# A change to a kernel

A Trainium2 kernel in raw Bass. Each change is traced through the code before it is run; then its result is given, and at the end why.

## The inputs

From the reference program:

~~~python
D_MODEL = 1024
BATCH = 1
SEQ = 256
DEPTH = 2
N_HEADS = 16
HEAD_DIM = D_MODEL // N_HEADS
N_KV_GROUPS = 4
HEADS_PER_GROUP = N_HEADS // N_KV_GROUPS
N_BRANCH = 3
CMP_LEN = 32
CMP_STRIDE = 16
CMP_HIDDEN = 4 * HEAD_DIM
SLC_LEN = 64
SLC_TOP_N = 16
WINDOW = 512
Q_BLOCK = 64
D_FF = 2816
CONV_WIDTH = 3
RMS_EPS = 1e-6
NEG_INF = -1e30
FORCE_SCORE = 1e30
GRID_W = 64
CTX_LEN = 256
N_MIXERS = 3
Q_BLOCK_2 = 128
ROPE_BASE = 10000.0
NORM_EPS = 1e-6
DIFF_DH = 64
DIFF_HEADS = D_MODEL // (2 * DIFF_DH)
GQA_DH = 128
GQA_HEADS = D_MODEL // GQA_DH
GQA_KV_HEADS = max(GQA_HEADS // 4, 1)
GQA_GROUP = GQA_HEADS // GQA_KV_HEADS
GLA_HEADS = 4
GLA_DK = D_MODEL // 2
GLA_DV = D_MODEL
GLA_DK_H = GLA_DK // GLA_HEADS
GLA_DV_H = GLA_DV // GLA_HEADS
GLA_GATE_RANK = 16
GLA_TAU = 16.0
GLA_CHUNK = 64
FFN_HIDDEN = ((8 * D_MODEL // 3 + 255) // 256) * 256
N_A = len(range(0, DEPTH, N_MIXERS))
N_B = len(range(1, DEPTH, N_MIXERS))
N_C = len(range(2, DEPTH, N_MIXERS))
def setup_inputs(seed=0):
    out = dict(first_inputs(seed))
    for name, value in second_inputs(seed + 1).items():
        if name != "x":
            out[name + "_2"] = value
    return out
def setup_inputs(seed=0):
    import zlib
    import numpy as np
    out = dict(_drawn_inputs(seed))
    spreads = {}
    factors = {'ada_b': 2.814,
     'kv_norm_g': 3.07,
     'kv_ada_b': 8.0,
     'cmp_pos': 3.199,
     'ada_b_2': 5.0,
     'norm1_g_2': 8.0,
     'norm2_g_2': 8.0,
     'diff_q_norm_2': 8.0,
     'diff_k_norm_2': 8.0,
     'diff_lambda_q1_2': 64.0,
     'diff_lambda_k1_2': 64.0,
     'diff_lambda_q2_2': 8.0,
     'diff_lambda_k2_2': 8.0,
     'diff_subln_2': 8.0,
     'gqa_q_norm_2': 8.0,
     'gqa_k_norm_2': 8.0}
    for name, (base, spread) in spreads.items():
        noise = np.random.default_rng([zlib.crc32(name.encode()), seed]).standard_normal(out[name].shape)
        drawn = base * np.exp(spread * noise) if base else spread * noise
        out[name] = jnp.asarray(drawn.astype(out[name].dtype))
    for name, factor in factors.items():
        out[name] = (out[name] * factor).astype(out[name].dtype)
    return out
~~~

## The kernel

This version passes the check below. Parts that the changes do not touch are left out, as marked.

~~~python
from contextlib import ExitStack, contextmanager
import concourse.bass as bass
import numpy as np
from concourse import mybir
F32 = mybir.dt.float32
F32R = mybir.dt.float32r
ALU = mybir.AluOpType
ACT = mybir.ActivationFunctionType
AX_X = mybir.AxisListType.X
P = 128
D = 1024
KC = D // P
# ... lines 13 to 15 left out
UNIT = 2048
WCOL = UNIT // KC
RING = 3
# ... lines 19 to 41 left out
    def done(self, ins, sem, label=None, by=1):
        ins.then_inc(sem, by)
        self.now[sem.name] = self.now.get(sem.name, 0) + by
        if label is not None:
            assert label not in self.marks, label
            self.marks[label] = self.now[sem.name]
    def at(self, label):
        return 1 if self.known is None else self.known[label]
def trace(nc, t, io, out, stop):
    ctx = ExitStack()
    with ctx:
# ... lines 53 to 57 left out
        w_hi = sb("w_hi", [P, RING, UNIT], F32R)
        w_lo = sb("w_lo", [P, RING, UNIT], F32R)
        ada = sb("ada", [P, ADA_RING, UNIT])
        xs = sb("xs", [P, 4, D])
        h_hi = sb("h_hi", [P, KC * 512], F32R)
        h_lo = sb("h_lo", [P, KC * 512], F32R)
        mid = sb("mid", [P, FC * 512])
# ... lines 65 to 70 left out
        modv = sb("modv", [P, 32, 16])
        modc = sb("modc", [P, 3, 16])
# ... lines 73 to 107 left out
        pe_s = sem("pe_s")
        dve_s = sem("dve_s")
        act_s = sem("act_s")
        pool_s = sem("pool_s")
# ... lines 112 to 155 left out
        def mv(s, j):
            return VECS.index(s["v0"] + j)
        def bias_col(p):
            v = VECS[p]
            if v < 9:
                return col_at["ada_b"] + v * KC
            if v < 11:
                return col_at["kv_ada_b"] + (v - 9) * KC
            if v < 20:
                return col_at["ada_b"] + (v - 2) * KC
            return col_at["ada_b_2"] + (v - 20) * KC
# ... lines 167 to 175 left out
        def norm_col(layer, sub, which):
            return col_at["norm_g"] + ((layer * 3 + sub) * 2 + which) * KC
        plan = [("prologue",)]
        N = dict(unit=0, vec=2, chunk=0, bstep=0, silu=0, step=[0, 0, 0])
        def add(kind, w_in, w_out, T, nvec, v0, g_pre, g_post, weight, steps, parts, bsteps, Td=None):
            hb, slots = (2048, 0) if len(subs) in (4, 5, 6) else (0, 0 if (Td or T) == 512 else 2048)
            s = dict(n=len(subs), kind=kind, Td=Td or T, hb=hb, slots=slots, A=1 if len(subs) == 4 else 0, xb=0 if T == 256 and len(subs) not in (3, 4) else 4, cs=(1, 0) if kind == "diff" else (0, 1),
                     ks=[3, 4, 5, 6, 7, 0, 1, 2] if kind == "diff" else list(range(KC)), w_in=w_in, w_out=w_out, T=T, v=N["vec"], nvec=nvec, v0=v0, dv=len(subs) in (0, 1, 2, 4, 6, 8), u=N["unit"], c=N["chunk"],
                     b=N["bstep"], sc=N["silu"], sb=list(N["step"]), g_pre=g_pre, g_post=g_post, weight=weight,
# ... lines 185 to 194 left out
        subs = []
        half, one = 0.5, 1.0
        add("ffn", io["ffn_w_in"][0, 0], io["ffn_w_out"][0, 0], 256, 5, 0, norm_col(0, 0, 0), norm_col(0, 0, 1), half, 11, 2, 11)
        add("conv", io["a_w_in"][0], io["a_w_out"][0], 256, 2, 3, norm_col(0, 1, 0), norm_col(0, 1, 1), one, 4, 3, 4)
        add("ffn", io["ffn_w_in"][0, 1], io["ffn_w_out"][0, 1], 256, 5, 6, norm_col(0, 2, 0), norm_col(0, 2, 1), half, 11, 2, 11)
        add("kv", io["kv_w"], None, 256, 0, 9, col_at["kv_norm_g"], None, one, 6, 1, 0)
        add("ffn", io["ffn_w_in"][1, 0], io["ffn_w_out"][1, 0], 256, 5, 11, norm_col(1, 0, 0), norm_col(1, 0, 1), half, 11, 2, 11)
        add("nsa", io["b_w_in"][0], io["b_w_out"][0], 256, 6, 14, norm_col(1, 1, 0), norm_col(1, 1, 1), one, 5, 1, 4)
        add("ffn", io["ffn_w_in"][1, 1], io["ffn_w_out"][1, 1], 256, 3, 17, norm_col(1, 2, 0), norm_col(1, 2, 1), half, 11, 2, 11)
        add("diff", io["diff_w_in_2"][0], io["diff_w_out_2"][0], 512, 0, 20, col_at["norm1_g_2"], None, one, 12, 1, 4)
        add("ffn", io["ffn_w_gu_2"][0], io["ffn_w_down_2"][0], 512, 3, 23, col_at["norm2_g_2"], None, one, 11, 2, 11)
        add("gqa", io["gqa_w_in_2"][0], io["gqa_w_out_2"][0], 512, 0, 26, col_at["norm1_g_2"] + KC, None, one, 6, 1, 4, Td=256)
        add("ffn", io["ffn_w_gu_2"][1], io["ffn_w_down_2"][1], 256, 1, 29, col_at["norm2_g_2"] + KC, None, one, 11, 2, 11)
        subs = subs[:stop]
# ... lines 209 to 265 left out
        class Wide:
            def __init__(w, s):
                w.diff = s["kind"] == "diff"
                w.dh = 64 if w.diff else 128
                w.hh = WCOL // w.dh
# ... lines 271 to 287 left out
            def nat(w, n):
                return mid[:, 8192 + n % 2 * D:8192 + n % 2 * D + w.tiles(n) * WCOL]
# ... lines 290 to 332 left out
        def h32(s, k, tt):
            o = D if tt and not s["A"] else 4 * D
            return mid[:, o + k * P:o + (k + 1) * P]
        def groups(s, tt):
            return ((0, 4), (4, 4)) if tt == 0 and not s["A"] else ((0, 1), (1, 1), (2, 2), (4, 2), (6, 2))
        def group_of(s, k, tt):
            return max(k0 for k0, n in groups(s, tt) if k0 <= k)
        def h32_group(s, k0, n, tt):
            o = D if tt and not s["A"] else 4 * D
            return mid[:, o + k0 * P:o + (k0 + n) * P].rearrange("p (k c) -> p k c", c=P)
        def h_group(buf, s, k0, n, tt):
            a = buf[:, s["hb"] + k0 * s["T"]:s["hb"] + (k0 + n) * s["T"]]
            return a.rearrange("p (k t) -> p k t", t=s["T"])[:, :, tt * P:(tt + 1) * P]
        def h32_pair(k):
            return mid[:, 6 * D + k * 256:6 * D + (k + 1) * 256].rearrange("p (t c) -> p t c", t=2)
        def xt(s, tt, k):
            return bank[(s["xb"] + 2 * tt + k // 4) % 8][:, k % 4 * P:(k % 4 + 1) * P]
# ... lines 350 to 352 left out
        def h_at(buf, s, k, tt, n=1):
            o = s["hb"] + k * s["T"] + tt * P
            return buf[:, o:o + n * P]
        def st(kind, tt, j):
            return norm_s[:, 4 * kind + tt, j:j + 1]
        def lo_mark(s, k, c=None):
            if s["T"] == 256:
                return (f"s{s['n']}", "lo", group_of(s, k, 1), 1)
            return (f"s{s['n']}", "lo", k, 1 if c is None else c)
        def early_half(s):
            return s is not None and s["kind"] == "diff"
        def tight(s):
            return s["n"] > 0 and s["T"] == 256 and not s["A"]
        def early_upd(prev):
            return prev["n"] + 1 < len(subs) and tight(subs[prev["n"] + 1])
        def second_pairs(s):
# ... lines 369 to 376 stand in the diff
            n = int(np.prod(shape))
            a = mid[:, at[0]:at[0] + n]
            at[0] += n
            return a
        kT = keep(2, GROUPS, 256).rearrange("p (b g t) -> p b g t", b=2, g=GROUPS)
        vn = keep(2, 2, 256).rearrange("p (b k c) -> p b k c", b=2, k=2)
        kcT = keep(NB)
        vc = keep(GROUPS * DH)
        dist = keep(2, 256).rearrange("p (t s) -> p t s", t=2)
# ... lines 386 to 403 left out
        qT = mid[:, 2048:4096].rearrange("p (c t) -> p c t", c=KC)
# ... lines 405 to 441 left out
        def _(sp):
# ... lines 443 to 463 left out
            def col_unit(w, c0):
                return w[:, bass.ds(c0, WCOL)].rearrange("(k p) n -> p k n", p=P)
# ... lines 466 to 474 left out
            for k in range(RING):
                if k == 2:
                    sp.wait_ge(ada_used, 4)
                load_unit(k, subs[0]["w_in"][:, k % 2 * FF + k // 2 * WCOL:k % 2 * FF + (k // 2 + 1) * WCOL].rearrange("(k p) n -> p k n", p=P), KC)
# ... lines 479 to 515 left out
            for s in subs:
                u = s["u"]
                if s["kind"] == "ffn":
                    first = ada_src(s["v"])
                    later = ada_src(s["v"] + 1) if s["nvec"] > 1 else (None, 0)
                    def block3(k0, i):
                        for k in range(3):
                            c0 = k * WCOL if i is None else i * (3 * WCOL) + k * WCOL
                            c1 = FF + k * WCOL if i is None else i * (3 * WCOL) + (FF + k * WCOL)
                            if i is not None or u + 2 * k >= RING:
                                load_unit(u + 2 * k, col_unit(s["w_in"], c0), KC, i, 6)
                            if i is not None or u + 2 * k + 1 >= RING:
                                load_unit(u + 2 * k + 1, col_unit(s["w_in"], c1), KC, i, 6)
                            k_vec = (1, 2) if after_kv(s) and i is None else (0, 2) if s["dv"] else (0, 1)
                            if k in k_vec and has_vec(s, i):
                                src, j0 = first if i is None else (later[0], later[1] - 1)
                                load_vec(s["v"], src, j0, k_vec.index(k), i)
                    for_steps(sp, s, block3)
                    for k in (9, 10):
                        load_unit(u + 2 * k, col_unit(s["w_in"], k * WCOL), KC)
                        load_unit(u + 2 * k + 1, col_unit(s["w_in"], FF + k * WCOL), KC)
# ... lines 537 to 539 left out
                elif s["kind"] == "conv":
# ... lines 541 to 543 left out
                    for n in range(12):
                        load_unit(u, col_unit(s["w_in"], (1, 2, 0)[n % 3] * D + n // 3 * WCOL), KC)
# ... lines 546 to 550 left out
                elif s["kind"] in ("kv", "nsa", "diff", "gqa"):
                    if s["kind"] in ("diff", "gqa"):
                        load_tables(s)
                    for k in range(s["units"]):
                        if s["kind"] == "nsa" and k == 4:
                            load_unit(u + k, s["w_in"][:, D:D + 48].rearrange("(k p) n -> p k n", p=P), KC, n=48)
                        else:
                            load_unit(u + k, col_unit(s["w_in"], k * WCOL), KC)
# ... lines 559 to 571 left out
        def _(pool):
# ... lines 573 to 597 left out
                t.done(g.memset(seen_c[:, tt, :], 1.0), pool_s, ("seen0", tt))
                pool.wait_ge(pool_s, t.at(("seen0", tt)))
                t.done(g.tensor_copy(dist_c[:, tt, :], iota_t[:, 0:N_CMP]), pool_s, ("distc0", tt))
                pool.wait_ge(pool_s, t.at(("distc0", tt)))
                for buf, fill in ((dist_c, MASKED), (seen_c, 0.0)):
                    last = g.affine_select(out=buf[:, tt, :], in_=buf[:, tt, :], compare_op=ALU.is_ge, fill=fill,
                                           base=-first_end, pattern=[[-CMP_STRIDE, N_CMP]], channel_multiplier=1)
                t.done(last, pool_s, ("distances", tt))
                pool.wait_ge(pool_s, t.at(("distances", tt)))
            def lo(s, k0, n, tt):
                tag = f"s{s['n']}"
                pool.wait_ge(act_s, t.at((tag, "hi", k0, tt)))
                t.done(g.tensor_tensor(h_group(h_lo, s, k0, n, tt), h32_group(s, k0, n, tt),
                                       h_group(h_hi, s, k0, n, tt).bitcast(F32), ALU.subtract), pool_s, (tag, "lo", k0, tt))
            def lo_pair(s, k, c):
                tag = f"s{s['n']}"
                pool.wait_ge(act_s, t.at((tag, "hi", k, c)))
                hi = h_at(h_hi, s, k, 2 * c, 2).bitcast(F32).rearrange("p (t c) -> p t c", t=2)
                dst = h_at(h_lo, s, k, 2 * c, 2).rearrange("p (t c) -> p t c", t=2)
                t.done(g.tensor_tensor(dst, h32_pair(k), hi, ALU.subtract), pool_s, (tag, "lo", k, c))
            def nsa_pool(tag):
                for J, (g_, tt, br, nk) in enumerate(nsa_jobs):
                    pool.wait_ge(dve_s, t.at((tag, "coef", J)))
                    pr = nsa_probs(J)[:, :, 0:nk]
                    cf = n_stat(J, 4).unsqueeze(2).broadcast_to([P, R, nk])
                    t.done(g.tensor_tensor(pr, pr, cf, ALU.mult), pool_s, (tag, "scaled", J))
# ... lines 624 to 632 stand in the diff
                            lo_pair(s, k, c)
                if s["kind"] == "nsa":
                    nsa_pool(f"s{s['n']}")
        @block.scalar
        def _(act):
            a = nc.scalar
            def split(n, i=None, per=0):
                if i is None and n >= n_units:
                    return
# ... lines 642 to 646 left out
                a.copy(w_hi[:, s, :], stage[:, s, :]).then_inc(hi_done, 1)
            def mid_split(s, j, i=None, first=False):
                T = s["Td"]
                o = s["slots"]
                slot = j % RING
# ... lines 652 to 668 left out
                a.copy(h_hi[:, o + slot * 2 * T:o + (slot + 1) * 2 * T], mid[:, bass.ds(c, 2 * T)]).then_inc(mhi_done, 1)
            def y_stats(s, tt):
# ... lines 671 to 681 left out
                t.done(a.activation(st(0, tt, 3), st(0, tt, 1), ACT.Sqrt, scale=1.0 / D, bias=st(0, tt, 2)), act_s, (tag, "root", tt))
            def x_norm(prev, s, tt):
# ... lines 684 to 700 left out
                t.done(a.activation(st(1, tt, 3), st(1, tt, 1), ACT.Sqrt, scale=1.0 / D, bias=st(1, tt, 2)), act_s, (tag, "xroot", tt))
                if tight(s):
                    return
                act.wait_ge(dve_s, t.at((tag, "rstd", tt)))
                t.done(a.activation(xn(tt)[:, 512:1024], xs[:, tt, 512:1024], ACT.Copy, scale=st(1, tt, 4)), act_s, (tag, "xnb", tt))
            def affine(s, k):
                tag = f"s{s['n']}"
                act.wait_ge(pe_s, t.at((tag, "tr", 0, k // 4)))
                t.done(a.activation(h32(s, k, 0), xt(s, 0, k), ACT.Identity, scale=modc[:, s["A"], k:k + 1],
                                    bias=modv[:, mv(s, 0), k:k + 1]), act_s, (tag, "h32", k, 0))
            def hi(s, k0, n, tt):
# ... lines 712 to 717 stand in the diff
                dst = h_at(h_hi, s, k, 2 * c, 2).rearrange("p (t c) -> p t c", t=2)
                t.done(a.copy(dst, h32_pair(k)), act_s, (tag, "hi", k, c))
            def first_half(prev, s):
                for tt in (2, 3):
                    x_norm(prev, s, tt)
                for k in s["ks"][0:5]:
                    hi_pair(s, k, 1)
            def boundary(prev, s):
                n_prev = prev["Td"] // P if prev and prev["bsteps"] else 0
# ... lines 727 to 734 left out
                else:
# ... lines 736 to 738 left out
                    act.wait_ge(dve_s, t.at((tag, "A", 0)))
                    for n_, (k0, n) in enumerate(groups(s, 0)):
                        for k in range(k0, k0 + n):
                            affine(s, k)
                        hi(s, k0, n, 0)
                        for g0, m_ in groups(s, 1)[3 * n_:3 * n_ + 3]:
                            hi(s, g0, m_, 1)
                    split(nu + 1)
                for tt in range(n_prev):
                    y_stats(prev, tt)
                    if tt == n_prev - 1 and s["T"] == 512:
                        act.wait_ge(w_used, nu)
                        for k in s["ks"][5:] if early_half(s) else s["ks"][0:2]:
                            hi_pair(s, k, s["cs"][0])
                    if tight(s) and tt == 1:
                        act.wait_ge(dve_s, t.at((tag, "A", 0)))
                        for k in range(4, KC):
                            affine(s, k)
                    x_norm(prev, s, tt)
                if tight(s):
# ... lines 759 to 765 stand in the diff
                            hi_pair(s, k, s["cs"][0])
                    for k in s["ks"]:
                        hi_pair(s, k, s["cs"][1])
                if n_prev:
                    split(nu + 1)
            tables_used = []
            def table(func):
                n = len(tables_used)
# ... lines 774 to 783 left out
            def kv_act(s, tag):
                u = s["u"]
                for n in range(6):
                    split(u + n + AHEAD)
                    if n in (0, 2) and s["n"] + 1 < len(subs):
                        for k0, m_ in groups(subs[s["n"] + 1], n // 2):
                            hi(subs[s["n"] + 1], k0, m_, n // 2)
# ... lines 791 to 801 left out
            def cmp_act(j):
                if j == 0:
                    act.wait_ge(dve_s, t.at("cmp_gin"))
                    t.done(a.activation(hx2, hx3, ACT.Tanh, scale=GELU_SCALE), act_s, "cmp_tanh")
# ... lines 806 to 813 left out
            def nsa_act(s, tag):
                u = s["u"]
                act.wait_ge(dve_s, t.at("q_scale"))
                for n in range(4):
                    split(u + n + AHEAD)
                    for q in range(2):
                        act.wait_ge(*unit_part(s, tag, n, q))
                        t.done(a.activation(qT[:, 2 * n + q, :], bank[2 * (n % 2) + q][:, 0:256], ACT.Copy,
                                            scale=q_scale[:, 2 * n + q:2 * n + q + 1]), act_s, (tag, "ev", n, q))
                split(u + 4 + AHEAD)
                act.wait_ge(w_used, u + 5)
                t.done(a.activation(gsig[:, :, :], bank[0][:, 0:96].rearrange("p (t c) -> p t c", t=2), ACT.Exp, scale=-1.0), act_s, (tag, "gexp"))
                jobs = nsa_jobs
                for J in range(len(jobs) + 5):
                    if J - 5 in nsa_closes:
# ... lines 829 to 831 left out
                        o = mid[:, 0:2048].rearrange("p (c t) -> p c t", c=KC)[:, 2 * g:2 * g + 2, tt * P:(tt + 1) * P]
                        t.done(a.copy(o, o_bank(K).rearrange("p (c q) -> p c q", c=2)), act_s, (tag, "o", K))
                    if J < len(jobs):
                        g, tt, br, nk = jobs[J]
                        pr = nsa_probs(J)
                        act.wait_ge(dve_s, t.at((tag, "bias", J)))
                        if br == 0:
                            ins = a.activation(pr[:, :, 0:nk], pr[:, :, 0:nk], ACT.Exp, scale=-1.0)
                        else:
                            for r in range(R):
                                ins = a.activation(pr[:, r, 0:nk], pr[:, r, 0:nk], ACT.Exp, scale=-1.0,
                                                   bias=n_stat(J, 0)[:, r:r + 1], accum_out=n_stat(J, 1)[:, r:r + 1])
                        t.done(ins, act_s, (tag, "exp", J))
                    if 0 <= J - 3 < len(jobs):
# ... lines 846 to 850 left out
                        act.wait_ge(pe_s, t.at((tag, "slot", n)))
# ... lines 852 to 854 left out
            def wide_act(s, tag):
# ... lines 856 to 859 left out
                for n in range(s["units"] + 1):
                    if n < s["units"]:
# ... lines 862 to 864 left out
                        for half in halves:
# ... lines 866 to 871 left out
                            else:
                                c0 = (n - w.nk) * WCOL
                                dst = w.v[:, 2 * half:2 * half + 2, c0:c0 + WCOL]
                                b = b.rearrange("p (k c) -> p k c", k=2)
                            t.done(a.copy(dst, b), act_s, (tag, "ev", n, half))
                        if n < w.nk:
# ... lines 878 to 880 left out
                            t.done(a.activation(w.sq[:, 0:nt * WCOL], w.nat(n), ACT.Square), act_s, (tag, "sq", n))
# ... lines 882 to 897 left out
            def diff_act(s, tag, w):
                jobs = diff_jobs
                for J in range(len(jobs) + 4):
# ... lines 901 to 905 left out
                    if J < len(jobs):
                        h, tt, k0 = jobs[J]
                        b, nk = J % 2, (4 - k0) * P
# ... lines 909 to 911 left out
                        for m_ in range(2):
                            ins = a.activation(probs_d[(J + 2) % 4][m_][:, 0:nk], bank[2 * b + m_][:, 0:nk], ACT.Exp,
                                               bias=d_max(J, slice(m_, m_ + 1)), accum_out=d_den(J, m_))
# ... lines 915 to 928 left out
                t.done(a.activation(ada_row[:, 64:96], ada_row[:, 32:64], ACT.Sqrt, scale=1.0 / P), act_s, (tag, "oroot"))
                gate(s, tag, 1)
                for h in range(8):
                    act.wait_ge(pe_s, t.at((tag, "ot", h)))
                    t.done(a.activation(mid[:, h * 512:(h + 1) * 512], bank[h % 4][:, :], ACT.Copy, scale=SUBLN), act_s, (tag, "evo", h))
# ... lines 934 to 936 left out
            def gqa_act(s, tag, w):
                jobs = gqa_jobs
                for J in range(len(jobs) + 3):
                    if J < len(jobs):
# ... lines 941 to 944 left out
                        t.done(a.activation(probs_g[b], bank[b][:, :], ACT.Exp, bias=astat[:, b, 1, 0:1],
# ... lines 946 to 959 left out
            for b, name in enumerate(("c", "c_2")):
                a.activation(cond[:, b, :, 0], bank[7][:, col_at[name]:col_at[name] + KC], ACT.Silu)
            t.done(a.activation(cond[:, 1, :, 1], bank[7][:, col_at["c_ctx_2"]:col_at["c_ctx_2"] + KC], ACT.Silu), act_s, "cond")
            table(ACT.Sqrt)
            t.marks["small_rows"] = load_rows(act, pieces[3:], rows_landed)
            for si, s in enumerate(subs):
                tag = f"s{si}"
                if s["A"] == 0:
# ... lines 968 to 1024 left out
        def _(dve):
            v = nc.vector
            def split(n, i=None, per=0):
# ... lines 1028 to 1031 left out
                v.tensor_tensor(w_lo[:, s, :], stage[:, s, :], w_hi[:, s, :].bitcast(F32), ALU.subtract).then_inc(lo_done, 1)
            def mid_split(s, j, i=None):
                T = s["Td"]
                o = s["slots"]
                slot = j % RING
                c = 2 * j * T if i is None else i * (2 * RING * T) + 2 * j * T
                r = slice(o + slot * 2 * T, o + (slot + 1) * 2 * T)
                dve.wait_ge(mhi_done, s["b"] + j + 1 + (0 if i is None else i * RING))
                v.tensor_tensor(h_lo[:, r], mid[:, bass.ds(c, 2 * T)], h_hi[:, r].bitcast(F32), ALU.subtract).then_inc(mlo_done, 1)
# ... lines 1041 to 1043 left out
            def vec_col(vi, i=None, z=5, o=0):
                dve.wait_ge(ada_sum, rv(vi) + 1 + (0 if i is None else i))
                src = bank[z][:, o:o + 16].rearrange("p (c s h) -> p s h c", c=4, s=2)
                for st in range(2):
                    if i is None:
                        dst, b = modv[:, vi, 8 * st:8 * st + 8], cols[:, bias_col(vi):bias_col(vi) + 8]
                    else:
                        flat = modv[:, :, :].rearrange("p v c -> p (v c)")
# ... lines 1052 to 1055 left out
            def acc_ops(vi, ks, i=None):
                b = 0 if VECS[vi] < 20 else 1
                for kk in ks:
# ... lines 1059 to 1061 left out
                    if k == 0 or kk == ks[0]:
# ... lines 1063 to 1073 left out
            def acc_col(vi, z, i=None):
# ... lines 1075 to 1081 left out
                for c in range(streams(vi)):
# ... lines 1083 to 1085 left out
                    if i is None:
                        dst, b = modv[:, vi, 8 * c:8 * c + 8], cols[:, bias_col(vi):bias_col(vi) + 8]
                    else:
                        dst = modv[:, :, :].rearrange("p v c -> p (v c)")[:, bass.ds(i * 16 + ((vi - 1) * 16 + 8 * c), 8)]
# ... lines 1090 to 1093 left out
            def mod_in(s, tag):
                dve.wait_ge(ada_col, max(rv(mv(s, 0)), rv(mv(s, 1))) + 1)
                for st in range(s["T"] // 256):
                    g = cols[:, s["g_pre"]:s["g_pre"] + 8]
                    t.done(v.scalar_tensor_tensor(out=modc[:, s["A"], 8 * st:8 * st + 8], in0=modv[:, mv(s, 1), 8 * st:8 * st + 8],
                                                  scalar=1.0, in1=g, op0=ALU.add, op1=ALU.mult), dve_s, (tag, "A", st))
# ... lines 1100 to 1138 left out
                        t.done(v.tensor_tensor(x, upd(h), x, ALU.add), dve_s, (tag, "x", tt, h))
            def x_norm(s, tt, meanwhile=()):
                tag = f"s{s['n']}"
                for f in meanwhile[0:1]:
                    f()
                mean(1, tt, (tag, "xss", tt, 0), (tag, "xmean0", tt))
                for f in meanwhile[1:]:
                    f()
                inverse(1, tt, (tag, "xroot", tt), (tag, "rstd", tt))
# ... lines 1148 to 1165 stand in the diff
            def affine_pair(s, k, c):
                tag = f"s{s['n']}"
                for tt in (2 * c, 2 * c + 1):
                    dve.wait_ge(pe_s, t.at((tag, "tr", tt, k // 4)))
                if c == s["cs"][1]:
                    dve.wait_ge(pool_s, t.at((tag, "lo", k, s["cs"][0])))
                t.done(v.tensor_scalar(h32_pair(k), xt_pair(c, k), modc[:, s["A"], 8 * c + k:8 * c + k + 1],
                                       modv[:, mv(s, 0), 8 * c + k:8 * c + k + 1], ALU.mult, ALU.add), dve_s, (tag, "h32", k, c))
            def lo_pair(s, k, c):
                tag = f"s{s['n']}"
                dve.wait_ge(act_s, t.at((tag, "hi", k, c)))
                hi = h_at(h_hi, s, k, 2 * c, 2).bitcast(F32).rearrange("p (t c) -> p t c", t=2)
                dst = h_at(h_lo, s, k, 2 * c, 2).rearrange("p (t c) -> p t c", t=2)
                t.done(v.tensor_tensor(dst, h32_pair(k), hi, ALU.subtract), dve_s, (tag, "lo", k, c))
            def first_half(s):
                mod_in(s, f"s{s['n']}")
                for tt in (2, 3):
                    x_norm(s, tt)
                for k in s["ks"]:
                    affine_pair(s, k, 1)
            def boundary(prev, s):
                n_prev = prev["Td"] // P if prev and prev["bsteps"] else 0
                if s is None:
                    for tt in range(n_prev):
                        y_update(prev, tt)
# ... lines 1191 to 1197 stand in the diff
                else:
                    dve.wait_ge(dve_s, t.at((tag, "A", 0)))
                    for f in one[8:12]:
                        f()
                    split(nu)
                    for f in one[12:]:
                        f()
                    split(nu + 1)
                for tt in range(n_prev):
                    y_update(prev, tt)
                    if s["T"] == 256:
                        x_norm(s, tt, one[0:4] if tt == 1 else (lambda: None, lambda: upd_second(prev)))
# ... lines 1210 to 1213 left out
                if n_prev:
                    for f in one[8:] if s["T"] == 256 else pair if n_prev == 2 else pair[4:]:
                        f()
                    if second_pairs(s):
                        for k in s["ks"]:
                            lo_pair(s, k, s["cs"][1])
                    split(nu + 1)
            def gate(s, tag, st):
                if st == 0:
                    dve.wait_ge(ada_col, rv(mv(s, 2)) + 1)
                gv = modv[:, mv(s, 2), 8 * st:8 * st + 8]
                if s["post"]:
                    t.done(v.scalar_tensor_tensor(out=modc[:, 2, 8 * st:8 * st + 8], in0=gv, scalar=s["weight"],
                                                  in1=cols[:, s["g_post"]:s["g_post"] + 8], op0=ALU.mult, op1=ALU.mult), dve_s, (tag, "G", st))
            def kv_dve(s, tag):
                u = s["u"]
                for n in range(6):
                    split(u + n + AHEAD)
                    if n in (0, 2) and s["n"] + 1 < len(subs):
                        for k in range(KC):
                            affine(subs[s["n"] + 1], k, n // 2, tag)
# ... lines 1235 to 1263 left out
            def nsa_dve(s, tag):
# ... lines 1265 to 1277 left out
                for J in range(len(jobs) + 3):
                    if J < len(jobs):
# ... lines 1280 to 1282 left out
                        if J >= 6:
                            dve.wait_ge(pe_s, t.at((tag, "slot", last_slot(J - 6))))
                        for r in range(R):
                            dve.wait_ge(pe_s, t.at((tag, "s", 2 * g + (tt if br else 0), r)))
                            ins = v.tensor_tensor_reduce(out=pr[:, r, 0:nk], in0=nsa_score(J, r), in1=d, scale=-slope(g, r), scalar=3.0e38,
                                                         op0=ALU.add, op1=ALU.min, accum_out=n_stat(J, 0)[:, r:r + 1])
                            t.done(ins, dve_s, (tag, "least", J, r))
                        if br == 0:
                            dve.wait_ge(dve_s, t.at((tag, "least", J, R - 1)))
                            least = n_stat(J, 0).unsqueeze(2).broadcast_to([P, R, nk])
                            t.done(v.tensor_tensor(pr[:, :, 0:nk], pr[:, :, 0:nk], least, ALU.subtract), dve_s, (tag, "bias", J))
                        else:
                            t.marks[(tag, "bias", J)] = t.now["dve_s"]
# ... lines 1296 to 1314 left out
                    if 0 <= J - 3 < len(jobs) and jobs[J - 3][3] > P:
# ... lines 1316 to 1319 left out
                        dve.wait_ge(pe_s, t.at((tag, "slot", n)))
# ... lines 1321 to 1323 left out
            def wide_dve(s, tag):
# ... lines 1325 to 1328 left out
                if w.diff:
# ... lines 1330 to 1334 left out
                    t.done(v.scalar_tensor_tensor(out=NEG_LAM, in0=stat[:, 29:30], scalar=-LAMBDA_INIT, in1=stat[:, 28:29],
                                                  op0=ALU.add, op1=ALU.subtract), dve_s, (tag, "lam"))
# ... lines 1337 to 1342 left out
                def make_tables(k):
                    cg, sg, gain = w.tables(4 * k)
                    for tt in range(2):
# ... lines 1346 to 1348 left out
                        for a_ in range(2):
                            for part in range(2):
                                o = a_ * 2 * q4 + part * q4
                                out_ = sg[:, tt * 256:(tt + 1) * 256].rearrange("p (h d) -> p h d", h=hh)[:, :, o:o + q4]
                                sin = flat_diag[:, 256 + tt * dh + o:256 + tt * dh + o + q4].unsqueeze(1).broadcast_to([P, hh, q4])
                                g0 = a_ * 2 * q4 + (1 - part) * q4
# ... lines 1355 to 1358 left out
                for n in range(s["units"]):
                    split(u + n + AHEAD)
                    if n < w.nk:
# ... lines 1362 to 1366 left out
                        t.done(v.reduce_sum(flat_astat[:, 0:k], w.sq[:, 0:nt * WCOL].rearrange("p (n d) -> p n d", d=dh), AX_X), dve_s, (tag, "rsum", n))
# ... lines 1368 to 1376 left out
                        if nt == 4:
                            c3 = nat[:, 512:1024].rearrange("p (t c) -> p t c", t=2)
                            v.tensor_tensor(c3, c3, gain.unsqueeze(1).broadcast_to([P, 2, WCOL]), ALU.mult)
# ... lines 1380 to 1392 left out
            def diff_dve(s, tag, w):
# ... lines 1394 to 1397 left out
                for J in range(len(jobs) + 1):
                    if J < len(jobs):
                        h, tt, k0 = jobs[J]
                        b, nk = J % 2, (4 - k0) * P
# ... lines 1402 to 1449 left out
            for c in range(KC):
# ... lines 1451 to 1461 left out
            for si, s in enumerate(subs):
                tag = f"s{si}"
                if s["A"] == 0:
# ... lines 1465 to 1514 left out
                elif s["kind"] == "conv":
                    w0 = col_at["a_conv"]
                    for j in range(4):
# ... lines 1518 to 1524 left out
                        for q in range(2):
# ... lines 1526 to 1541 left out
                            w = lambda m: cols[:, w0 + m * KC + k:w0 + m * KC + k + 1]
# ... lines 1543 to 1590 left out
        def _(pe):
# ... lines 1592 to 1618 left out
            def acc_sum(vi, z, i=None):
                pe.wait_ge(acc_s, acc_base(vi) + (8 if i is None else i * 8))
                pe.wait_ge(ada_col, rv(vi) + (0 if i is None else i - 1))
                for st in range(streams(vi)):
                    for c in range(KC):
# ... lines 1624 to 1629 left out
            def cols_product(s, dst, slot, q, first=False):
                T, ks = s["T"], s["ks"]
                if first and T == 512:
                    tag = f"s{s['n']}"
                    pe.wait_ge(dve_s, t.at((tag, "h32", ks[3], s["cs"][1])))
                    for part in range(2):
                        for k in ks:
                            h0 = s["hb"] + k * T
                            wh = w_hi[:, slot, k * WCOL + q * P:k * WCOL + (q + 1) * P]
                            wl = w_lo[:, slot, k * WCOL + q * P:k * WCOL + (q + 1) * P]
                            if part == 0:
                                pe.wait_ge(act_s, t.at((tag, "hi", k, s["cs"][1])))
                                m.matmul(dst[:, 0:T], wh, h_hi[:, h0:h0 + T], start=(k == ks[0]), stop=False)
                                m.matmul(dst[:, 0:T], wl, h_hi[:, h0:h0 + T], start=False, stop=False)
                            else:
                                pe.wait_ge(pool_s, t.at((tag, "lo", k, s["cs"][0])))
# ... lines 1646 to 1651 stand in the diff
                            pe.wait_ge(act_s, t.at((f"s{s['n']}", "hi", group_of(s, k, 1), 1)))
                            h0 = s["hb"] + k * T
                            wh = w_hi[:, slot, k * WCOL + q * P:k * WCOL + (q + 1) * P]
                            wl = w_lo[:, slot, k * WCOL + q * P:k * WCOL + (q + 1) * P]
# ... lines 1656 to 1663 stand in the diff
                            ins = m.matmul(dst[:, 0:T], wh, h_lo[:, h0:h0 + T], start=False, stop=(k == KC))
                    return ins
                for k in ks:
                    if first:
                        pe.wait_ge(pool_s, t.at(lo_mark(s, k)))
                    h0 = s["hb"] + k * T
                    wh = w_hi[:, slot, k * WCOL + q * P:k * WCOL + (q + 1) * P]
                    wl = w_lo[:, slot, k * WCOL + q * P:k * WCOL + (q + 1) * P]
                    m.matmul(dst[:, 0:T], wh, h_hi[:, h0:h0 + T], start=(k == ks[0]), stop=False)
                    m.matmul(dst[:, 0:T], wh, h_lo[:, h0:h0 + T], start=False, stop=False)
                    ins = m.matmul(dst[:, 0:T], wl, h_hi[:, h0:h0 + T], start=False, stop=(k == ks[-1]))
                return ins
            def turn(s, tt):
                tag = f"s{s['n']}"
                for h in range(2):
                    pe.wait_ge(*((dve_s if tight(s) else act_s, t.at((tag, "xnb", tt))) if h else (dve_s, t.at((tag, "xn", tt)))))
                    for k in range(4 * h, 4 * h + 4):
                        ins = m.transpose(xt(s, tt, k), xn(tt)[:, k * P:(k + 1) * P], ident[:, :])
                    t.done(ins, pe_s, (tag, "tr", tt, h))
            def gate(s, tag, c):
                if s["post"]:
                    gv = modc[:, 2, 8 * c:8 * c + 8]
                    pe.wait_ge(dve_s, t.at((tag, "G", c)))
                else:
                    gv = modv[:, mv(s, 2), 8 * c:8 * c + 8]
                    pe.wait_ge(ada_col, max(rv(mv(s, 2)), rv(s["v"] + 2) if s["dv"] else 0) + 1)
# ... lines 1690 to 1695 left out
            def down(s, tag, after, after_s):
# ... lines 1697 to 1710 left out
                def products(j, i, tt, kcs=(0, 1), halves=((0, 1),)):
                    slot, ms = (u + j) % RING, j % RING
                    for hs in halves:
                        for kc in kcs:
                            first = i is None and j == 0 and kc == 0
                            last = j == nb - 1 and kc == 1 and i is None
                            r = o + (2 * ms + kc) * T + tt * P
                            passes = ((h_hi, w_hi), (h_hi, w_lo), (h_lo, w_hi))
                            for n, (a_, w_) in enumerate(passes):
                                for h in hs:
                                    ins = m.matmul(y_bank(T, tt, h)[:, :], a_[:, r:r + P],
                                                   w_[:, slot, kc * D + h * 512:kc * D + (h + 1) * 512],
                                                   start=first and n == 0, stop=last and n == 2)
# ... lines 1724 to 1765 left out
            def rows_product(s, tag, dst, slot, tt, width, first):
                T, ks = s["T"], s["ks"]
                if first and second_pairs(s):
                    tag = f"s{s['n']}"
                    pe.wait_ge(dve_s, t.at((tag, "h32", ks[3], s["cs"][0])))
                    for part in range(2):
                        for k in ks:
                            r = slice(s["hb"] + k * T + tt * P, s["hb"] + k * T + (tt + 1) * P)
                            c = slice(k * width, (k + 1) * width)
                            if part == 0:
                                pe.wait_ge(act_s, t.at((tag, "hi", k, s["cs"][0])))
                                m.matmul(dst, h_hi[:, r], w_hi[:, slot, c], start=(k == ks[0]), stop=False)
                                m.matmul(dst, h_hi[:, r], w_lo[:, slot, c], start=False, stop=False)
                            else:
                                pe.wait_ge(pool_s, t.at((tag, "lo", k, s["cs"][0])))
                                ins = m.matmul(dst, h_lo[:, r], w_hi[:, slot, c], start=False, stop=(k == ks[-1]))
                    return ins
                if first and T == 512 and tt // 2 == s["cs"][0]:
# ... lines 1784 to 1791 stand in the diff
                    m.matmul(dst, h_hi[:, r], w_hi[:, slot, c], start=(k == ks[0]), stop=False)
                    m.matmul(dst, h_hi[:, r], w_lo[:, slot, c], start=False, stop=False)
                    ins = m.matmul(dst, h_lo[:, r], w_hi[:, slot, c], start=False, stop=(k == ks[-1]))
                return ins
            def kv_pe(s, tag):
                u, T = s["u"], s["T"]
                for n in range(6):
                    pe.wait_ge(lo_done, u + n + 1)
                    if n == 1:
                        pe.wait_ge(ada_col, rv(subs[s["n"] - 1]["v"] + 4) + 1)
                    for q in range(2):
# ... lines 1803 to 1806 left out
                        if n in (3, 5):
                            ins = rows_product(s, tag, bank[2 * (n % 2)][:, q * 256:(q + 1) * 256], (u + n) % RING, q, WCOL, False)
# ... lines 1809 to 1818 left out
            def cmp_first(tag):
# ... lines 1820 to 1823 left out
                pe.wait_ge(pool_s, t.at(lo_mark(subs[4], KC - 1)))
                for q in range(2):
                    for c in range(KC):
                        for kv in range(2):
                            ins = m.matmul(bank[4][64 * kv:64 * kv + 64, 0:256], blk_in(kv, q * KC + c), cmp_weight(q, kv, c),
                                           start=(q == 0 and c == 0), stop=(q == 1 and c == KC - 1), tile_position=(0, 64 * kv))
                            if c == KC - 1:
# ... lines 1831 to 1849 left out
            def nsa_pe(s, tag):
# ... lines 1851 to 1876 left out
                for J in range(len(jobs) + 4):
# ... lines 1878 to 1891 left out
                    if 0 <= J - 3 < len(jobs):
# ... lines 1893 to 1895 left out
                        for kt in range((nk + P - 1) // P):
# ... lines 1897 to 1901 left out
                            t.done(ins, pe_s, (tag, "slot", n))
# ... lines 1903 to 1929 left out
            def wide_pe(s, tag):
                w, u = Wide(s), s["u"]
                for n in range(s["units"] + 1):
                    if n < s["units"]:
# ... lines 1934 to 1936 left out
                        if n == 1 and not w.diff:
                            pe.wait_ge(dve_s, t.at(lo_mark(s, s["ks"][-1], s["cs"][1])))
                        for tt in order:
# ... lines 1940 to 1942 left out
                            ins = rows_product(s, tag, w.out_bank(n, half)[:, tt % 2 * WCOL:(tt % 2 + 1) * WCOL],
                                               (u + n) % RING, tt, WCOL, n == 0 and tt % 2 == 0)
# ... lines 1945 to 1951 left out
                    if 0 <= i < w.nk:
# ... lines 1953 to 1955 left out
                        for c in range(2):
                            for tt in range(w.tiles(i)):
                                o = tt * WCOL + c * P
# ... lines 1959 to 1966 left out
                for J in range(len(jobs) + lag + 1):
                    if J < len(jobs):
                        h, tt, k0 = jobs[J]
# ... lines 1970 to 1972 left out
                        if w.diff:
                            for m_ in range(2):
                                r = slice(64 * m_, 64 * m_ + 64)
                                ins = m.matmul(bank[2 * b + m_][:, 0:(4 - k0) * P], w.qT[r, h, tt * P:(tt + 1) * P],
                                               w.kT[r, h, k0 * P:512], start=True, stop=True)
# ... lines 1978 to 1980 left out
                    if 0 <= J - lag < len(jobs):
                        i = J - lag
                        h, tt, k0 = jobs[i]
# ... lines 1984 to 1987 left out
                        for kt in range(4 - k0):
# ... lines 1989 to 1993 left out
                    if 0 <= J - lag - 1:
                        i = J - lag - 1
                        h, tt, k0 = jobs[i]
# ... lines 1997 to 2042 left out
            for si, s in enumerate(subs):
                tag = f"s{si}"
                u, c, T = s["u"], s["c"], s["T"]
                def up_step(j, i, parts, banks, first, also=None):
                    k = 0 if i is None else i * 3
                    for part in range(parts):
                        n = u + parts * j + part
                        pe.wait_ge(lo_done, n + 1 + k * parts)
                        for q in range(2):
# ... lines 2052 to 2062 left out
                            ins.then_inc(w_used if q else part_done[part], 1)
# ... lines 2064 to 2066 left out
                if s["kind"] == "ffn":
                    def block3(j0, i):
                        for j in range(3):
                            first = i is None and j == 0
# ... lines 2071 to 2153 left out
~~~

## The check

Each version is built for the chip and then run in the instruction-level simulator with its race detector on. The run must end, and the outputs must be finite and agree with the reference within bounds. A version can fail by a data race, a semaphore race, a deadlock, NaN or inf, wrong values, a read of memory that it has not written, or a refusal by the build. The simulator fills memory that was never written with NaN and refuses most reads of bytes that still belong to an earlier tile. The race detector takes semaphore waits and drains, with what follows from them, as order. Queue order serves between TensorE's matmuls and transposes, except in the row-tile case below; on another engine it does not order a compute instruction's write after an earlier compute instruction's read, whatever the distance. It also counts as data races, when nothing orders them, two engines on one PSUM bank and 32-partition quadrant, reads included; two matmuls from different row tiles of one tiling mode into one bank and quadrant; and two Pool instructions in which different Q7 cores both read or both write the same 16 partitions, the cores being counted from each operand's start partition. A wait on an engine's compute instruction covers its earlier compute instructions. Most reads of SBUF or PSUM bytes last written under another tensor's name are refused, padding included.

## Change 1, to the kernel above

~~~diff
--- before.py
+++ after.py
@@ -369,8 +369,11 @@
             return s["T"] == 512 and not early_half(s)
         def on_act(s, k, tt):
             return tt == 0 and s["T"] == 256 and (s["n"] == 0 or tight(s) and k >= 4)
-        def lo_second(s, k0, tt):
-            return tight(s) and tt == 0 and k0 == 4
+        def slices(s):
+            return [4, 5, 6, 7, 0, 1, 2, 3] if tight(s) else list(range(KC))
+        def lo_groups(s, tt):
+            g = groups(s, tt)
+            return g[3:] + g[:3] if tight(s) and tt else g
         KEEP = FC * 256
         at = [KEEP]
         def keep(*shape):
@@ -624,9 +627,8 @@
             for s in subs:
                 if s["T"] == 256:
                     for tt in range(2):
-                        for k0, n in groups(s, tt):
-                            if not lo_second(s, k0, tt):
-                                lo(s, k0, n, tt)
+                        for k0, n in lo_groups(s, tt):
+                            lo(s, k0, n, tt)
                 else:
                     for c in s["cs"][0:1] if second_pairs(s) else s["cs"]:
                         for k in s["ks"]:
@@ -712,6 +714,13 @@
                 tag = f"s{s['n']}"
                 act.wait_ge(act_s if on_act(s, k0, tt) else dve_s, t.at((tag, "h32", k0 + n - 1, tt)))
                 t.done(a.copy(h_group(h_hi, s, k0, n, tt), h32_group(s, k0, n, tt)), act_s, (tag, "hi", k0, tt))
+            def hi_turned(s, k0, n):
+                tag = f"s{s['n']}"
+                act.wait_ge(pe_s, t.at((tag, "tr", 1, 0)))
+                for k in range(k0, k0 + n):
+                    ins = a.activation(h_at(h_hi, s, k, 1), xt(s, 1, k), ACT.Identity, scale=modc[:, s["A"], k:k + 1],
+                                       bias=modv[:, mv(s, 0), k:k + 1])
+                t.done(ins, act_s, (tag, "hi", k0, 1))
             def hi_pair(s, k, c):
                 tag = f"s{s['n']}"
                 act.wait_ge(dve_s, t.at((tag, "h32", k, c)))
@@ -759,7 +768,10 @@
                     for k0, n in groups(s, 0):
                         hi(s, k0, n, 0)
                     for k0, n in groups(s, 1):
-                        hi(s, k0, n, 1)
+                        if k0 < 4:
+                            hi_turned(s, k0, n)
+                        else:
+                            hi(s, k0, n, 1)
                 if n_prev and s["T"] == 512:
                     if not early_half(s):
                         for k in s["ks"][2:]:
@@ -1148,18 +1160,16 @@
                 t.done(v.tensor_scalar(xn(tt)[:, 0:512], xs[:, tt, 0:512], st(1, tt, 4), None, ALU.mult), dve_s, (tag, "xn", tt))
                 if tight(s):
                     t.done(v.tensor_scalar(xn(tt)[:, 512:1024], xs[:, tt, 512:1024], st(1, tt, 4), None, ALU.mult), dve_s, (tag, "xnb", tt))
-                if tight(s) and tt == 1:
-                    dve.wait_ge(act_s, t.at((tag, "hi", 4, 0)))
-                    t.done(v.tensor_tensor(h_group(h_lo, s, 4, 4, 0), h32_group(s, 4, 4, 0),
-                                           h_group(h_hi, s, 4, 4, 0).bitcast(F32), ALU.subtract), dve_s, (tag, "lo", 4, 0))
             def affine(s, k, tt, src_tag):
                 tag = f"s{s['n']}"
                 dve.wait_ge(pe_s, t.at((src_tag, "tr", tt, k // 4)))
+                if tight(s) and tt == 1 and k < 4:
+                    dve.wait_ge(act_s, t.at((tag, "hi", 2, 1)))
                 if s["A"]:
                     if tt:
                         dve.wait_ge(pool_s, t.at((tag, "lo", group_of(s, k, 0), 0)))
                     else:
-                        dve.wait_ge(dve_s if k >= 4 else pool_s, t.at((src_tag, "lo", group_of(subs[s["n"] - 1], k, 0), 0)))
+                        dve.wait_ge(pool_s, t.at((src_tag, "lo", group_of(subs[s["n"] - 1], k, 0), 0)))
                         dve.wait_ge(pool_s, t.at((src_tag, "lo", group_of(subs[s["n"] - 1], k, 1), 1)))
                 t.done(v.tensor_scalar(h32(s, k, tt), xt(s, tt, k), modc[:, s["A"], k:k + 1], modv[:, mv(s, 0), k:k + 1], ALU.mult, ALU.add),
                        dve_s, (tag, "h32", k, tt))
@@ -1191,7 +1201,7 @@
                     return
                 tag = f"s{s['n']}"
                 nu = s["u"]
-                one = [lambda k=k, tt=tt: affine(s, k, tt, tag) for tt in range(2) for k in range(KC)]
+                one = [lambda k=k, tt=tt: affine(s, k, tt, tag) for tt in range(2) for k in (slices(s) if tt else range(KC))]
                 pair = [lambda k=k, c=c: affine_pair(s, k, c) for c in (s["cs"][1:] if early_half(s) else s["cs"]) for k in s["ks"]]
                 if n_prev:
                     split(nu)
@@ -1646,6 +1656,20 @@
                                 pe.wait_ge(dve_s, t.at((tag, "lo", k, s["cs"][1])))
                                 ins = m.matmul(dst[:, 0:T], wh, h_lo[:, h0:h0 + T], start=False, stop=(k == ks[-1]))
                     return ins
+                if first and tight(s):
+                    for part in range(2):
+                        for k in slices(s) if part else ks:
+                            h0 = s["hb"] + k * T
+                            wh = w_hi[:, slot, k * WCOL + q * P:k * WCOL + (q + 1) * P]
+                            wl = w_lo[:, slot, k * WCOL + q * P:k * WCOL + (q + 1) * P]
+                            if part == 0:
+                                pe.wait_ge(act_s, t.at((f"s{s['n']}", "hi", group_of(s, k, 1), 1)))
+                                m.matmul(dst[:, 0:T], wh, h_hi[:, h0:h0 + T], start=(k == ks[0]), stop=False)
+                                m.matmul(dst[:, 0:T], wl, h_hi[:, h0:h0 + T], start=False, stop=False)
+                            else:
+                                pe.wait_ge(pool_s, t.at(lo_mark(s, k)))
+                                ins = m.matmul(dst[:, 0:T], wh, h_lo[:, h0:h0 + T], start=False, stop=(k == 3))
+                    return ins
                 if first and T == 256:
                     for k in range(KC + 1):
                         if k < KC:
@@ -1656,8 +1680,6 @@
                             m.matmul(dst[:, 0:T], wh, h_hi[:, h0:h0 + T], start=(k == 0), stop=False)
                             m.matmul(dst[:, 0:T], wl, h_hi[:, h0:h0 + T], start=False, stop=False)
                         if k:
-                            if lo_second(s, k - 1, 0):
-                                pe.wait_ge(dve_s, t.at((f"s{s['n']}", "lo", 4, 0)))
                             pe.wait_ge(pool_s, t.at(lo_mark(s, k - 1)))
                             h0 = s["hb"] + (k - 1) * T
                             wh = w_hi[:, slot, (k - 1) * WCOL + q * P:(k - 1) * WCOL + (q + 1) * P]
@@ -1784,8 +1806,6 @@
                     pe.wait_ge(pool_s, t.at(lo_mark(s, ks[-1], tt // 2)))
                 for k in ks:
                     if first:
-                        if lo_second(s, k, 0):
-                            pe.wait_ge(dve_s, t.at((f"s{s['n']}", "lo", 4, 0)))
                         pe.wait_ge(pool_s, t.at(lo_mark(s, k, tt // 2 if T == 512 else None)))
                     r = slice(s["hb"] + k * T + tt * P, s["hb"] + k * T + (tt + 1) * P)
                     c = slice(k * width, (k + 1) * width)
~~~

### Trace

1. Hunks in order.
- Helpers: `lo_second` goes; `slices(s)` gives 4..7,0..3 for tight units; `lo_groups(s, tt)` rotates the tt=1 groups.
- Pool loop: every group, (4,4) of tt=0 included, now goes to Pool, which reads `mid` and `h_hi` and writes `h_lo`.
- Scalar: new `hi_turned` reads PSUM `xt(s, 1, k)` and writes `h_hi`, marking `("hi", k0, 1)` on `act_s`.
- Scalar boundary: `hi_turned` serves k0<4 at tt=1, `hi` serves the rest.
- Vector `x_norm`: the Vector subtraction for (4,4) at tt=0 and its `act_s` wait are removed.
- Vector `affine`: new wait on `("hi", 2, 1)` for tight, tt=1, k<4; the A branch now waits on `pool_s` only.
- Vector `one`: the tt=1 half follows `slices(s)`.
- Tensor `cols_product`: new two-part branch for tight units.
- Tensor, twice: `lo_second` waits on `dve_s` are dropped.

2. Which units are tight? `tight` asks n>0, T==256 and A==0. A is 1 only for n=4, and n=7, 8, 9 have T=512. Tight units are 1, 2, 3, 5, 6 and 10. Their groups are (0,4),(4,4) at tt=0 and (0,1),(1,1),(2,2),(4,2),(6,2) at tt=1. `g[3:] + g[:3]` gives (4,2),(6,2),(0,1),(1,1),(2,2). All five marks still exist, once each.

3. Pool at tt=0. For (4,4), `lo` waits on `("hi", 4, 0)`. That `hi` waits through `on_act` on `act_s` for `("h32", 7, 0)`, since k=4 is on Scalar. So the h32 bytes at mid[4D+512:5D] are ordered before the Pool read. For (0,4), `hi` waits on `dve_s` for `("h32", 3, 0)`. Both are ordered. Operands are SBUF, legal for Pool.

4. `hi_turned` operands. `xt(s, 1, k)` for k=0..3 is bank (xb+2)%8, columns k*128. It waits on `("tr", 1, 0)`, the last of those four transposes. Output `h_at(h_hi, s, k, 1)` is [P,128] in SBUF at hb+k*256+128, the same place `h_group` uses at tt=1. Is `modc` ready? In the boundary, Scalar waits on `("A", 0)` before the affines of k=4..7, and that comes before these calls. `modv` is covered by the `ada_col` wait in front of A. Are the old readers of `h_hi` done? The transposes stand behind the earlier matmuls on the Tensor queue, which complete in program order, so the `tr` wait covers them.

5. Bank conflict between Scalar and Vector. Vector order at tt=1 is k=4,5,6,7 in bank (xb+3)%8, then k=0..3 in bank (xb+2)%8. Scalar's `hi_turned` touches only bank (xb+2)%8. For k=0 Vector first waits on `("hi", 2, 1)`, which follows (0,1) and (1,1) on Scalar. The bank × quadrant rule on the Trainium skill's PSUM page is met by that wait.

6. Cycle check. Scalar: hi(0,4,0), hi(4,4,0), hi_turned(0), hi_turned(1), hi_turned(2,2), hi(4,2,1), hi(6,2,1). The last two need h32 5 and 7 at tt=1, which Vector issues before its wait on `("hi", 2, 1)`. The turned ones need only the transposes. No circle appears here.

7. Pool at tt=1, with unit 1. `lo` is unchanged: `pool.wait_ge(act_s, t.at((tag, "hi", k0, tt)))`, then it reads `h32_group(s, k0, n, tt)` and `h_group(h_hi, ...)`. First trip (4,2): `("hi", 4, 1)` came from `hi`, which waited on `("h32", 5, 1)` at `dve_s`. Ordered. Second (6,2): through `("h32", 7, 1)`. Ordered.
Third (0,1): it reads mid[D:D+128]. Who writes that? Vector's `affine(s, 0, 1, tag)`, now after k=7. Does `("hi", 0, 1)` still imply it? `hi_turned(s, 0, 1)` waits only on `pe_s`, and Vector's write itself waits for `("hi", 2, 1)`, which is later than `("hi", 0, 1)`. The implication has been reversed.

8. Could another Pool wait carry it? The most Pool has seen of Vector by then is `("h32", 7, 1)`, through `("hi", 6, 1)`. Vector's order is 4,5,6,7,0,1,2,3, so h32 of 0, 1, 2 and 3 at tt=1 lie after that point. Groups (1,1) and (2,2) wait on `("hi", 1, 1)` and `("hi", 2, 1)`, both earlier on Scalar than `("hi", 6, 1)`, so they add nothing. The `act_s` counter holds no information on the four later Vector writes. Pool's read of mid[D:D+512] and Vector's write of it are unordered: a read-after-write race in each tight unit, first in unit 1.

9. Would the detector meet the pair? Between Pool and Vector it takes only waits and drains as order, and no wait in `lo` names `dve_s`. Timing need not be unlucky. After `("hi", 6, 1)` Pool runs two subtractions and then (0,1), while Vector writes k=0 after k=7; even if Vector is ahead in time, no edge exists. Values might come out right or use stale `mid`.

10. `cols_product`. Part 0 starts at k=0 with `start=(k == ks[0])` and waits on `hi` of the tt=1 group. Since Scalar does tt=0 first, both halves of columns are covered. Part 1 goes 4..7,0..3 and stops at k=3. `lo_mark` gives group marks at tt=1, and all tt=0 `lo` come earlier on Pool. Eight `h_lo` products follow sixteen `h_hi` ones; the accumulation group is sound.

11. `rows_product` for kv (unit 3): k=0 waits on `("lo", 0, 1)`, which is after every tt=0 `lo` and after (4,1) and (6,1). The removed Vector wait is replaced by the Pool mark. In unit 4's `affine`, `src_tag` marks of unit 3 all exist on `pool_s`, and tight is false there, so the new wait is skipped.

12. Weighing. Space, legality, accumulation flags and the wait graph hold on the printed lines. The fault is the lost order from Vector's h32 write (k<4, tt=1) to Pool's `lo` read, which holds on every schedule as an unordered pair. Wrong values from stale `mid` are only possible and would be seen later than the race report. The forecast is a data race in unit 1.

Verdict before the run: it fails with a data race (chance of passing: 4 in 100).

### Result

The version failed with a data race.

~~~text
RaceCondition: Single-core race (core 0)
READ(mid) without proper synchronization with prior op WRITE(mid) which is DVE instruction #184, but this READ is only synchronized with DVE instructions through #183.
Prior Instruction I-4851 : DVE TensorScalarPtr wait:S[act_s]>=50 out=[dt.float32@mid_set+1024:[[11264, 128], [1, 128]]] in=[dt.float32@bank_set+1024:[[4096, 128], [1, 128]], dt.float32@modc_set:[[48, 128], [1, 1]], dt.float32@modv_set+48:[[512, 128], [1, 1]]] op0=AluOpType.mult reverse0=False op1=AluOpType.add reverse1=False apply_transpose=False is_tensor_scalar_addr=False is_scalar_tensor_tensor=False is_tensor_tensor_scan=False negate_second_output=False  update:S[dve_s]++1
Current Instruction I-1283 :  PL TensorTensor wait:S[act_s]>=48 out=[dt.float32r@h_lo_set+128:[[4096, 128], [1, 128]]] in=[dt.float32@mid_set+1024:[[11264, 128], [1, 128]], dt.float32@h_hi_set+128:[[4096, 128], [1, 128]]] op=AluOpType.subtract  update:S[pool_s]++1
~~~

## Trying a fix

Steps 7 and 8 found it: Vector's write #184 at `mid_set+1024` is `("h32", 0, 1)`, behind `act_s` 50; Pool reads it after `act_s` 48, knowing Vector only through #183. `lo` must itself wait on `dve_s`, also for groups (1,1) and (2,2).

~~~diff
--- before.py
+++ after.py
@@ -611,4 +611,6 @@
                 tag = f"s{s['n']}"
                 pool.wait_ge(act_s, t.at((tag, "hi", k0, tt)))
+                if tight(s) and tt == 1 and k0 < 4:
+                    pool.wait_ge(dve_s, t.at((tag, "h32", k0 + n - 1, tt)))
                 t.done(g.tensor_tensor(h_group(h_lo, s, k0, n, tt), h32_group(s, k0, n, tt),
                                        h_group(h_hi, s, k0, n, tt).bitcast(F32), ALU.subtract), pool_s, (tag, "lo", k0, tt))
~~~

Each of the three groups now waits for its last h32 write, which covers the earlier ones on Vector. Vector's own wait is for `("hi", 2, 1)`, which needs only transposes and earlier Scalar work, so no circle forms. Tensor's part 1 inherits the order through the `lo` marks. The remaining risk is a left-out line that relied on `hi` to imply h32, or on `(6, 1)` being the last `lo`; that seems less likely than a pass. Chance of passing: 84 in 100.

The patched version passed the check.

The run confirms that the new `dve_s` wait cures the race: Pool gets the order its data needs, and each of the three groups waits for its own last write. The patched version was not run on a chip. "`lo` must itself wait" is too narrow: a wait in the Pool loop before the call would serve as well.

## Why change 1 failed

The check's stated rule decides: off TensorE, only waits and drains, with what follows from them, order engine accesses. Before the change `hi` waited for `"h32"`, so Pool's wait on `"hi"` also proved that `mid` was written. A chip would be exposed too: the Trainium skill's architecture overview calls unsynced concurrent access to one memory a real hazard, and stale `mid` would give a wrong `h_lo` (not run).

The trace in hindsight. The forecast was right, by the true cause. Step 7 decided it, with "The implication has been reversed", and step 8 bounded what Pool knows of Vector. Step 11 is false in one point: the printed `kv_pe` calls `rows_product` with `first` set to `False`, so neither the wait on `("lo", 0, 1)` nor the removed Vector wait is reached there, and its order has to come from an earlier wait on the Tensor queue. Step 9 miscounts: after the wait on `("hi", 6, 1)`, only the subtraction of (6,2) stands before (0,1). Neither slip touches the forecast. The result settles the question of step 9: the detector met the pair. "Unit 1" in steps 8 and 12 stays likely, since the message names no unit. The patched version bears out the conclusions of steps 3 to 6 and 10 in the simulator only, namely the Pool group (4,4), the reads of PSUM by `hi_turned`, the absence of a cycle and the accumulation order. Step 4's bank and buffer reuse also rested partly on left-out lines.

To carry over. When a producer such as `hi` is changed to read a different source, check each consumer that used its mark as proof that the old source, here `h32` in `mid`, was already written, and where the consumer still reads that source and no other chain of waits puts its read after the write, add a wait that does.
